# Two-layer transformer with differential attention, gated recurrence and gated feed-forward

A Trainium2 kernel in Tile, and a series of changes to it. Each change is traced through the code, then its result is given.

The kernel keeps the residual stream `xT` feature-major in SBUF and runs two layers: normalisation, projections, four recurrent heads (`hgrn_head`), four attention heads, a gated merge and a feed-forward block. Each fp32 operand of a projection is split into a high and a low `F32R` part, and `mm3` issues three matmuls per product into a PSUM bank, in most projections one of `pm`. A recurrent head builds its score matrix `A` from levels 64 down to 0, with factor tiles that share the four slots of tag `fac` and score banks that come from `pside`. Data dependencies, and the waits for a slot until every accessor of its earlier tile has finished, are generated from the tile accesses. `behind` and `tc.issue_after` add edges that fix only the order in which instructions are issued.

## The inputs

The reference program's inputs, by name, type and shape:

~~~text
x: float32 [1, 512, 1024]
positions: int32 [1, 512]
w_in: float32 [2, 1024, 6144]
da_lambda: float32 [2, 4, 64]
da_norm: float32 [2, 512]
hg_lb_logits: float32 [2, 2, 512]
hg_norm: float32 [2, 512]
w_a: float32 [2, 512, 1024]
w_b: float32 [2, 512, 1024]
w_o: float32 [2, 1024, 1024]
attn_norm: float32 [2, 1024]
ffn_norm: float32 [2, 1024]
w_gate: float32 [2, 1024, 2816]
w_up: float32 [2, 1024, 2816]
w_down: float32 [2, 2816, 1024]
final_norm: float32 [1024]
~~~

## The kernel

This version passes the check below.

~~~python
import math
from contextlib import ExitStack
import concourse.bass as bass
import concourse.tile as tile
from concourse import mybir
from concourse.masks import make_identity
from concourse._compat import with_exitstack
F32 = mybir.dt.float32
F32R = mybir.dt.float32r
I32 = mybir.dt.int32
I8 = mybir.dt.int8
AF = mybir.ActivationFunctionType
ALU = mybir.AluOpType
AX = mybir.AxisListType
PSUM = bass.MemoryType.PSUM
P = 128
D = 1024
DC = D // P
T = 512
TC = T // P
LAYERS = 2
HEADS = 4
FFN = 2816
FC = FFN // P
EPS = 1e-6
THETA = 500000.0
ROT = 16
FAC = 4
A_Q, A_K, A_V, B_Q, B_FF, B_FB, B_I, B_G, G_A, G_B = (
    0, 512, 1024, 1536, 2048, 2560, 3072, 3584, 4096, 5120)
V_ATT, V_FFN, V_DA, V_HG, V_LB = 0, 16, 32, 40, 48
def _bits(x, n):
    m, e = math.frexp(x)
    return math.ldexp(math.floor(m * (1 << n)), e - n)
@with_exitstack
def kernel_body(
    ctx: ExitStack,
    tc: tile.TileContext,
    x: bass.AP,
    small: bass.AP,
    positions: bass.AP,
    w_in: bass.AP,
    da_lambda: bass.AP,
    w_a: bass.AP,
    w_b: bass.AP,
    w_o: bass.AP,
    w_gate: bass.AP,
    w_up: bass.AP,
    w_down: bass.AP,
    final_norm: bass.AP,
    out: bass.AP,
):
    nc = tc.nc
    PE, DVE, ACT, POOL = nc.tensor, nc.vector, nc.scalar, nc.gpsimd
    load = nc.sync.dma_start
    urgent = tc.high_priority
    def act(o, i, func, bias=None, scale=None, accum=None):
        kw = {}
        if bias is not None:
            kw["bias"] = bias
        if scale is not None:
            kw["scale"] = scale
        if accum is not None:
            kw["accum_out"] = accum
        return ACT.activation(o, i, func, **kw)
    def tt(o, a, b, op):
        return DVE.tensor_tensor(o, a, b, op)
    def stt(o, a, s, b, op0, op1):
        return DVE.scalar_tensor_tensor(o, a, s, b, op0, op1)
    def tsc(o, a, s1, s2, op0, op1=None):
        if op1 is None:
            return DVE.tensor_scalar(o, a, s1, None, op0)
        return DVE.tensor_scalar(o, a, s1, s2, op0, op1)
    def split_act(src, hi, lo):
        return ACT.copy(hi, src), tt(lo, src, hi.bitcast(F32), ALU.subtract)
    def behind(ins, other):
        tc.add_manual_dep(ins.ins, other.ins.name,
                          mybir.DependencyInfo(mybir.DependencyClass.NoSync, mybir.DependencyReason.DATA),
                          reason="keep the tensor engine from waiting")
    cp = ctx.enter_context(tc.tile_pool(name="const", bufs=1))
    wp = ctx.enter_context(tc.tile_pool(name="wraw", bufs=2))
    hp = ctx.enter_context(tc.tile_pool(name="wsplit", bufs=3))
    pm = ctx.enter_context(tc.tile_pool(name="pmain", bufs=4, space=PSUM))
    pside = ctx.enter_context(tc.tile_pool(name="pside", bufs=4, space=PSUM))
    sm = ctx.enter_context(tc.tile_pool(name="small", bufs=2))
    def bank(name="s"):
        return pside.tile([P, T], F32, tag="s", name=name)
    def mbank(name="m"):
        return pm.tile([P, T], F32, tag="m", name=name)
    ident = cp.tile([P, P], F32, name="ident")
    make_identity(nc, ident)
    ones = cp.tile([P, P], F32, name="ones")
    DVE.memset(ones, 1.0)
    ones_r = cp.tile([P, P], F32R, name="ones_r")
    DVE.tensor_copy(ones_r, ones)
    fixed = cp.tile([P, 2], F32, name="fixed")
    eps, one = fixed[:, 0:1], fixed[:, 1:2]
    DVE.memset(eps, EPS)
    DVE.memset(one, 1.0)
    seg = cp.tile([P, 8 * 65], F32, name="seg")
    DVE.memset(seg, 1.0)
    DVE.memset(seg.rearrange("p (b c) -> p b c", c=65)[:, :, 0:1], 0.0)
    masks = cp.tile([P, 5, P], I8, name="masks")
    vecs = cp.tile([P, 64], F32, name="vecs")
    cos = cp.tile([P, TC, 8], F32, name="cos")
    sin = cp.tile([P, TC, 8], F32, name="sin")
    dcoef = cp.tile([P, LAYERS, 2], F32, name="dcoef")
    lbt = cp.tile([P, 8], F32, name="lbt")
    ln1m = cp.tile([P, 8], F32, name="ln1m")
    dgain = cp.tile([P, 8], F32, name="dgain")
    rcol = cp.tile([P, TC], F32, name="rcol")
    rcol8 = cp.tile([P, TC], F32, name="rcol8")
    xT = cp.tile([P, DC, T], F32, name="xT")
    hh = cp.tile([P, DC, T], F32R, tag="hh", name="hh")
    hl = cp.tile([P, DC, T], F32R, tag="hl", name="hl")
    rbc = cp.tile([P, T], F32, name="rbc")
    sacc = cp.tile([P, T], F32, name="sacc")
    def normed(src, c, gain):
        hi = act(hh[:, c, :], src, AF.Copy, scale=gain)
        return hi, stt(hl[:, c, :], src, gain, hh[:, c, :].bitcast(F32), ALU.mult, ALU.subtract)
    def squares(c, first):
        if first:
            act(sacc, xT[:, c, :], AF.Square)
        else:
            sq = sm.tile([P, T], F32, tag="sq", name="sq")
            act(sq, xT[:, c, :], AF.Square)
            tt(sacc, sacc, sq, ALU.add)
    def absorb(c, gain, first):
        normed(xT[:, c, :], c, gain)
        squares(c, first)
    def rsqrt_mean(o, ps, n):
        act(o, ps, AF.Ln, bias=eps, scale=1.0 / n)
        return act(o, o, AF.Exp, scale=-0.5)
    def row_scale(cols):
        sh = sm.tile([P, T], F32R, tag="sqh", name="sqh", bufs=1)
        sl = sm.tile([P, T], F32R, tag="sql", name="sql", bufs=1)
        _, mark = split_act(sacc, sh, sl)
        ps = bank("ssx")
        behind(PE.matmul(ps, ones_r, sh, start=True, stop=False), mark)
        PE.matmul(ps, ones_r, sl, start=False, stop=True)
        done = rsqrt_mean(rbc, ps, D)
        if cols:
            pt = bank("rt")
            for i in range(TC):
                PE.transpose(pt[:, i * P:(i + 1) * P], rbc[:, i * P:(i + 1) * P], ident)
            DVE.tensor_copy(rcol, pt.rearrange("p (i c) -> p i c", c=P)[:, :, 0])
            tsc(rcol8, rcol, 0.125, None, ALU.mult)
        return done
    def wload(src):
        _, k, c = src.shape
        raw = wp.tile([P, 2048], F32, tag="raw", name="raw")
        v = raw[:, :k * c].rearrange("p (k c) -> p k c", c=c)
        load(v, src)
        return v
    def wsplit(v):
        _, k, c = v.shape
        hi = hp.tile([P, 1024], F32R, tag="hi", name="hi")[:, :k * c].rearrange("p (k c) -> p k c", c=c)
        lo = hp.tile([P, 1024], F32R, tag="lo", name="lo")[:, :k * c].rearrange("p (k c) -> p k c", c=c)
        split_act(v, hi, lo)
        return hi, lo
    def rows(w, k0, nk, c0, n):
        return w[k0 * P:(k0 + nk) * P, c0:c0 + n].rearrange("(k p) c -> p k c", p=P)
    def mm3(ps, lh, ll, rh, rl, start, stop):
        PE.matmul(ps, lh, rh, start=start, stop=False)
        PE.matmul(ps, lh, rl, start=False, stop=False)
        PE.matmul(ps, ll, rh, start=False, stop=stop)
    def project_fm(w, cols, evac, k=DC, ah=None, al=None):
        ah = hh if ah is None else ah
        al = hl if al is None else al
        width = 2048 // k
        i = 0
        while i < len(cols):
            n = 1
            while n * P < width and i + n < len(cols) and cols[i + n] == cols[i] + n * P:
                n += 1
            with urgent():
                raw = wload(rows(w, 0, k, cols[i], n * P))
            for j in range(n):
                with urgent():
                    wh, wl = wsplit(raw[:, :, j * P:(j + 1) * P])
                ps = mbank()
                for c in range(k):
                    mm3(ps, wh[:, c, :], wl[:, c, :], ah[:, c, :], al[:, c, :], c == 0, c == k - 1)
                with urgent():
                    evac(i + j, ps)
            i += n
    def project_tm(w, c0, evac):
        ps = [mbank() for _ in range(TC)]
        for g in range(2):
            with urgent():
                raw = wload(rows(w, 4 * g, 4, c0, 512))
            for s in range(2):
                with urgent():
                    wh, wl = wsplit(raw[:, 2 * s:2 * s + 2, :])
                for t in range(TC):
                    for j in range(2):
                        c = 4 * g + 2 * s + j
                        tok = slice(t * P, (t + 1) * P)
                        mm3(ps[t], hh[:, c, tok], hl[:, c, tok], wh[:, j, :], wl[:, j, :],
                            c == 0, c == DC - 1)
        for t in range(TC):
            with urgent():
                evac(t, ps[t])
    lnexp = ACT.preload_act_table_set("natural_log_exp_and_others")
    for j in range(5):
        b = 1 << j
        m = masks[:, j, :]
        POOL.memset(m, 1)
        POOL.affine_select(out=m, in_=m, pattern=[[-b, P // b], [0, b]], base=0, channel_multiplier=1,
                           compare_op=ALU.is_ge, fill=0)
        POOL.affine_select(out=m, in_=m, pattern=[[b, P // b], [0, b]], base=b - 1, channel_multiplier=-1,
                           compare_op=ALU.is_ge, fill=0)
    with tc.tile_pool(name="init", bufs=1, reuse_waits="tile") as ip:
        posi = ip.tile([P, TC], I32, name="posi")
        lam = ip.tile([P, 512], F32, name="lam")
        raws = []
        with urgent():
            ACT.dma_start(vecs, small)
            for c in range(DC):
                if c % 4 == 0:
                    raw = wp.tile([P, 2048], F32, tag="raw", name="raw").rearrange("p (k d c) -> p k d c", k=4, d=2)
                load(xT[:, c, :], x[c * P:(c + 1) * P, :])
                src = w_in[0][c * P:(c + 1) * P, B_FF:B_FF + 2 * 512].rearrange("p (d c) -> p d c", d=2)[:, :, 0:2 * P]
                (ACT if c < 2 else nc.sync).dma_start(raw[:, c % 4], src)
                raws.append(raw[:, c % 4])
            load(posi, positions.rearrange("o (c p) -> p (o c)", p=P))
        load(lam, da_lambda.rearrange("l a b -> (l a b)").unsqueeze(0).to_broadcast([P, 512]))
        norms = []
        first = [mbank(), mbank(), bank("m"), bank("m")]
        for c in range(DC):
            with urgent():
                if c % 2 == 0:
                    hi, lo = [hp.tile([P, 1024], F32R, tag=tag, name=tag).rearrange("p (k d c) -> p k d c", k=2, d=2)
                              for tag in ("hi", "lo")]
                wh, wl = hi[:, c % 2], lo[:, c % 2]
                gain = vecs[:, V_ATT + c:V_ATT + c + 1]
                norms.append((act(hh[:, c, :], xT[:, c, :], AF.Copy, scale=gain), DVE.tensor_copy(wh, raws[c])))
                sq = sm.tile([P, T], F32, tag="sq", name="sq") if c else sacc
                norms.append((act(sq, xT[:, c, :], AF.Square),
                              stt(hl[:, c, :], xT[:, c, :], gain, hh[:, c, :].bitcast(F32), ALU.mult, ALU.subtract)))
                norms.append((None, tt(wl, raws[c], wh.bitcast(F32), ALU.subtract)))
                if c:
                    norms.append((None, tt(sacc, sacc, sq, ALU.add)))
            for i in range(4):
                cs = slice(i % 2 * P, (i % 2 + 1) * P)
                mm3(first[i], wh[:, i // 2, cs], wl[:, i // 2, cs], hh[:, c, :], hl[:, c, :], c == 0, c == DC - 1)
        with urgent():
            for j in range(2):
                queue = [n[j] for n in norms if n[j] is not None]
                for a, b in zip(queue, queue[1:]):
                    behind(b, a)
        with tc.issue_after(norms[-1][1].ins):
            lv = lam.rearrange("p (g j e) -> p g j e", j=2, e=64)
            lp = ip.tile([P, 4, 64], F32, name="lp")
            tt(lp, lv[:, :, 0, :], lv[:, :, 1, :], ALU.mult)
            ls = ip.tile([P, 4], F32, name="ls")
            DVE.tensor_reduce(ls, lp, AX.X, ALU.add)
            act(ls, ls, AF.Exp)
            for l in range(LAYERS):
                lam_init = 0.8 - 0.6 * math.exp(-0.3 * l)
                DVE.memset(dcoef[:, l, 0:1], 1.0)
                tt(dcoef[:, l, 1:2], ls[:, 2 * l + 1:2 * l + 2], ls[:, 2 * l:2 * l + 1], ALU.subtract)
                tsc(dcoef[:, l, 1:2], dcoef[:, l, 1:2], -lam_init, None, ALU.add)
                tsc(dgain[:, 4 * l:4 * l + 4], vecs[:, V_DA + 4 * l:V_DA + 4 * l + 4],
                    1.0 - lam_init, None, ALU.mult)
            lg = vecs[:, V_LB:V_LB + 16].rearrange("p (d l h) -> p d l h", d=2, l=2)
            sme = ip.tile([P, 2, 2, 4], F32, name="sme")
            smx = ip.tile([P, 2, 4], F32, name="smx")
            tt(smx, lg[:, :, 0, :], lg[:, :, 1, :], ALU.max)
            for l in range(2):
                tt(sme[:, :, l, :], lg[:, :, l, :], smx, ALU.subtract)
            sme_f = sme.rearrange("p d l h -> p (d l h)")
            act(sme_f, sme_f, AF.Exp)
            tt(smx, sme[:, :, 0, :], sme[:, :, 1, :], ALU.add)
            smx_f = smx.rearrange("p d h -> p (d h)")
            DVE.reciprocal(smx_f, smx_f)
            for l in range(2):
                tt(sme[:, :, l, :], sme[:, :, l, :], smx, ALU.mult)
            lbv = lbt.rearrange("p (d h) -> p d h", d=2)
            tt(lbv, sme[:, :, 0, :], sme[:, :, 1, :], ALU.add)
            tt(lbv, lbv, sme[:, :, 0, :], ALU.subtract)
            act(ln1m, lbt, AF.Ln, bias=one, scale=-1.0)
            scaled_in = row_scale(True)
            sins = []
            invf = ip.tile([P, 8], F32, name="invf")
            for i in range(8):
                DVE.memset(invf[:, i:i + 1], THETA ** (-2.0 * i / ROT))
            posf = ip.tile([P, TC], F32, name="posf")
            DVE.tensor_copy(posf, posi)
            ang = ip.tile([P, TC, 8], F32, name="ang")
            tt(ang, posf.unsqueeze(2).to_broadcast([P, TC, 8]),
               invf.unsqueeze(1).to_broadcast([P, TC, 8]), ALU.mult)
            ang = ang.rearrange("p a b -> p (a b)")
            magic = 1.5 * 2.0 ** 23
            tau = 2.0 * math.pi
            c1 = _bits(tau, 8)
            c2 = _bits(tau - c1, 8)
            c3 = _bits(tau - c1 - c2, 8)
            c4 = tau - c1 - c2 - c3
            lim = 3.1415925
            for dst, quarter in ((sin, 0.0), (cos, 0.25)):
                n = ip.tile([P, 32], F32, tag="n", name="n")
                nh = ip.tile([P, 32], F32, tag="nh", name="nh")
                r = ip.tile([P, 32], F32, tag="r", name="r")
                tsc(n, ang, 1.0 / tau, quarter, ALU.mult, ALU.add)
                tsc(n, n, magic, None, ALU.add)
                tsc(n, n, -magic, None, ALU.add)
                tsc(nh, n, 1.0 / 256, magic, ALU.mult, ALU.add)
                tsc(nh, nh, -magic, 256.0, ALU.add, ALU.mult)
                tt(n, n, nh, ALU.subtract)
                stt(r, nh, -c1, ang, ALU.mult, ALU.add)
                for part, c in ((n, c1), (nh, c2), (n, c2), (nh, c3), (n, c3), (nh, c4), (n, c4)):
                    stt(r, part, -c, r, ALU.mult, ALU.add)
                if quarter:
                    tsc(r, r, 0.5 * math.pi, None, ALU.add)
                tsc(r, r, lim, -lim, ALU.min, ALU.max)
                with tc.issue_after(scaled_in.ins):
                    sins.append(act(dst.rearrange("p a b -> p (a b)"), r, AF.Sin))
            with tc.issue_after(sins[-1].ins):
                lnexp = ACT.preload_act_table_set("natural_log_exp_and_others")
    def sigmoid(v):
        act(v, v, AF.Exp, scale=-1.0)
        act(v, v, AF.Ln, bias=one)
        return act(v, v, AF.Exp, scale=-1.0)
    def head_squares(ps):
        sq = sm.tile([P, T], F32, tag="sq", name="hsq")
        act(sq, ps, AF.Square)
        sh = sm.tile([P, T], F32R, tag="sqh", name="sqh", bufs=1)
        sl = sm.tile([P, T], F32R, tag="sql", name="sql", bufs=1)
        first = ACT.copy(sh, sq)
        tt(sl, sq, sh.bitcast(F32), ALU.subtract)
        return (ps, sq, sh, sl), first
    def head_norm(ps, sq, sh, sl, gain, mark):
        ss = bank("hss")
        mm = PE.matmul(ss, ones_r, sh, start=True, stop=False)
        if mark is not None:
            behind(mm, mark)
        PE.matmul(ss, ones_r, sl, start=False, stop=True)
        rsqrt_mean(sq, ss, P)
        stt(sq, ps, gain, sq, ALU.mult, ALU.mult)
        return sq
    def hgrn_head(l, h, q, z, sg, vB, oh, ol, hgp):
        flat = lambda v: v.rearrange("p d c -> p (d c)")
        blocks = lambda v: v.rearrange("p (b c) -> p b c", c=64)
        lk = hgp.tile([P, 2, T], F32, tag="lk", name="lk")
        cum = hgp.tile([P, 2, 8, 65], F32, tag="cum", name="cum")
        DVE.memset(cum[:, :, :, 0:1], 0.0)
        g16 = cum.rearrange("p d b c -> p (d b) c")[:, :, 1:65]
        lk16, z16 = blocks(flat(lk)), blocks(flat(z))
        act(lk, z, AF.Abs)
        act(lk, lk, AF.Exp, scale=-1.0)
        act(lk, lk, AF.Ln, bias=one)
        if l == 0:
            stt(g16, z16, 0.0, lk16, ALU.min, ALU.subtract)
            tt(lk16, g16, z16, ALU.subtract)
        else:
            stt(flat(lk), flat(z), 0.0, flat(lk), ALU.min, ALU.subtract)
            for d in range(2):
                col = slice(4 * d + h, 4 * d + h + 1)
                tsc(lk[:, d, :], lk[:, d, :], ln1m[:, col], None, ALU.add)
            act(g16, lk16, AF.Exp)
            for d in range(2):
                col = slice(4 * d + h, 4 * d + h + 1)
                act(cum[:, d, :, 1:65], cum[:, d, :, 1:65], AF.Ln, bias=lbt[:, col])
            tt(g16, g16, lk16, ALU.max)
            tt(lk, lk, z, ALU.subtract)
        kk = z
        act(kk, lk, AF.Exp)
        k0, k1 = kk[:, 0, :], kk[:, 1, :]
        tt(k0, k0, k1, ALU.add)
        ev = lambda v, i: v.rearrange("p b (c two) -> p b c two", two=2)[:, :, :, i]
        tt(ev(blocks(k1), 1), ev(blocks(lk[:, 0, :]), 0), ev(cum[:, 0, :, 1:65], 1), ALU.add)
        tt(ev(blocks(k1), 0), ev(blocks(lk[:, 1, :]), 1), ev(cum[:, 1, :, 1:65], 0), ALU.add)
        act(k1, k1, AF.Exp)
        tt(kk, kk, q.unsqueeze(1).to_broadcast([P, 2, T]), ALU.mult)
        for d in range(2):
            row = cum[:, d].rearrange("p b c -> p (b c)")
            DVE.tensor_tensor_scan(row, seg, row, 0.0, ALU.mult, ALU.add)
        cf, cb, xb = cum[:, 0, :, 1:65], cum[:, 1, :, 1:65], cum[:, 1, :, 0:64]
        af, ab = blocks(lk[:, 0, :]), blocks(lk[:, 1, :])
        tt(af, af, cf, ALU.subtract)
        tt(ab, ab, xb, ALU.add)
        tot = cum[:, :, :, 64]
        pre = sm.tile([P, 2, 4, 2], F32, tag="pre", name="pre")
        suf = sm.tile([P, 2, 4, 2], F32, tag="suf", name="suf")
        dec = sm.tile([P, 2, 4], F32, tag="dec", name="dec")
        t2 = tot.rearrange("p d (b two) -> p d b two", two=2)
        DVE.memset(pre[:, :, :, 0], 0.0)
        DVE.tensor_copy(pre[:, :, :, 1], t2[:, :, :, 0])
        DVE.tensor_copy(suf[:, :, :, 1], t2[:, :, :, 1])
        tt(suf[:, :, :, 0], t2[:, :, :, 0], t2[:, :, :, 1], ALU.add)
        def chunk_states(d):
            f = hgp.tile([P, 2, T], F32, tag="fac", name="fs", bufs=FAC)
            early, late = slice(0, 6), slice(2, 8)
            span = lambda v, r: v[:, d].rearrange("p b two -> p (b two)")[:, r].unsqueeze(2).to_broadcast([P, 6, 64])
            Q, K = blocks(f[:, 0, :]), blocks(f[:, 1, :])
            if d == 0:
                qr, kr = late, early
                tt(Q[:, qr], cf[:, qr], span(pre, qr), ALU.add)
                tt(K[:, kr], af[:, kr], span(suf, kr), ALU.add)
            else:
                qr, kr = early, late
                tt(Q[:, qr], span(suf, qr), xb[:, qr], ALU.subtract)
                tt(K[:, kr], ab[:, kr], span(pre, kr), ALU.add)
            act(Q[:, qr], Q[:, qr], AF.Exp)
            act(K[:, kr], K[:, kr], AF.Exp)
            qc, kc = slice(qr.start * 64, qr.stop * 64), kr.start // 2
            tt(f[:, 0, qc], f[:, 0, qc], q[:, qc], ALU.mult)
            return f, kc
        def turned(f, kc):
            pt = bank("kt")
            for i in range(3):
                c = (kc + i) * P
                PE.transpose(pt[:, i * P:(i + 1) * P], f[:, 1, c:c + P], ident)
            kt = hgp.tile([P, 3, P], F32, tag="kt", name="kt")
            return kt, ACT.copy(kt.rearrange("p i c -> p (i c)"), pt[:, :3 * P])
        def states(d, kt, kc, *marks):
            ps = bank("st")
            for i in range(3):
                mm = PE.matmul(ps[:, i * P:(i + 1) * P], kt[:, i, :], vB[:, kc + i, h * P:(h + 1) * P],
                               start=True, stop=True)
                for mark in marks:
                    behind(mm, mark)
            S = hgp.tile([P, 3, P], F32, tag=f"S{d}", name="S")
            order = (0, 1, 2) if d == 0 else (2, 1, 0)
            for n, i in enumerate(order):
                if n == 0:
                    DVE.tensor_copy(S[:, i, :], ps[:, i * P:(i + 1) * P])
                else:
                    stt(S[:, i, :], S[:, order[n - 1], :], dec[:, d, kc + i:kc + i + 1],
                        ps[:, i * P:(i + 1) * P], ALU.mult, ALU.add)
            return S
        def level(L):
            f = hgp.tile([P, 2, T], F32, tag="fac", name="fl", bufs=FAC)
            Q, K = blocks(f[:, 0, :]), blocks(f[:, 1, :])
            if L == 64:
                side = lambda v, i: v.rearrange("p (b two) c -> p b two c", two=2)[:, :, i]
                of, ob = [tot[:, d].rearrange("p (b two) -> p b two", two=2)[:, :, 0:1].to_broadcast([P, 4, 64])
                          for d in range(2)]
                act(side(Q, 1), side(cf, 1), AF.Exp)
                act(side(K, 1), side(ab, 1), AF.Exp)
                tt(side(Q, 0), ob, side(xb, 0), ALU.subtract)
                tt(side(K, 0), side(af, 0), of, ALU.add)
                act(side(Q, 0), side(Q, 0), AF.Exp)
                mark = act(side(K, 0), side(K, 0), AF.Exp)
            else:
                side = lambda v, i: v.rearrange("p b (n two c) -> p b n two c", two=2, c=L)[:, :, :, i]
                mid = lambda v: side(v, 0)[:, :, :, L - 1:L].to_broadcast([P, 8, 32 // L, L])
                of, ob = mid(cf), mid(cb)
                tt(side(Q, 1), side(cf, 1), of, ALU.subtract)
                tt(side(K, 1), side(ab, 1), ob, ALU.subtract)
                tt(side(Q, 0), ob, side(xb, 0), ALU.subtract)
                tt(side(K, 0), side(af, 0), of, ALU.add)
                mark = act(f, f, AF.Exp)
            tt(f[:, 0, :], f[:, 0, :], q, ALU.mult)
            return f[:, 1, :], f[:, 0, :], mark
        A = hgp.tile([P, TC, P], F32, tag="A", name="A")
        def scores(K, Q, mark):
            ps = bank("sc")
            for s in range(TC):
                c = slice(s * P, (s + 1) * P)
                mm = PE.matmul(ps[:, c], K[:, c], Q[:, c], start=True, stop=True)
                behind(mm, mark)
            return ps.rearrange("p (i c) -> p i c", c=P), mm
        def place(L, pv):
            if L == 64:
                ACT.copy(A, pv)
            elif L >= 16:
                for i in range(64 // L):
                    c = slice(i * 2 * L, (i + 1) * 2 * L)
                    ACT.copy(A[c, :, c], pv[c, :, c])
            else:
                j = (2 * L).bit_length() - 1 if L else 0
                DVE.copy_predicated(A, masks[:, j, :].unsqueeze(1).to_broadcast([P, TC, P]), pv)
        ff, fk = chunk_states(0)
        fb, bk = chunk_states(1)
        kf, _ = turned(ff, fk)
        kb, turn = turned(fb, bk)
        done = None
        for L in (64, 32, 16, 8, 4, 2):
            *kq, mark = level(L)
            if L == 32:
                behind(act(dec, suf[:, :, :, 0], AF.Exp), turn)
                S = [states(0, kf, fk, turn, mark), states(1, kb, bk, turn, mark)]
            if done is not None:
                place(done[0], scores(*done[1], mark)[0])
            done = (L, kq)
        kh = hgp.tile([P, 2, T], F32R, tag="fac", name="kh", bufs=FAC)
        kl = hgp.tile([P, 2, T], F32R, tag="fac", name="kl", bufs=FAC)
        mark = ACT.copy(kh, kk)
        tt(kl, kk, kh.bitcast(F32), ALU.subtract)
        pv, mark = scores(*done[1], mark)
        place(2, pv)
        for i in (1, 0):
            ps = bank("nr")
            behind(PE.matmul(ps, ones_r, kh[:, i, :], start=True, stop=False), mark)
            PE.matmul(ps, ones_r, kl[:, i, :], start=False, stop=True)
            place(i, ps.rearrange("p (i c) -> p i c", c=P))
        po = bank("po")
        last = None
        for c in range(TC):
            tok = slice(c * P, (c + 1) * P)
            terms = [(vB[:, c, h * P:(h + 1) * P], A[:, c, :])]
            if c < TC - 1:
                terms.insert(0, (S[1][:, c, :], fb[:, 0, tok]))
            if c > 0:
                terms.insert(0, (S[0][:, c - 1, :], ff[:, 0, tok]))
            for i, (a, b) in enumerate(terms):
                mm = PE.matmul(po[:, tok], a, b, start=i == 0, stop=i == len(terms) - 1)
                if last is not None:
                    behind(mm, last)
                last = mm
        g = V_HG + 4 * l + h
        parts, first = head_squares(po)
        with tc.issue_after(first.ins):
            mark = sigmoid(sg)
        o = head_norm(*parts, vecs[:, g:g + 1], mark)
        tt(o, o, sg, ALU.mult)
        split_act(o, oh, ol)
    def rope(v, tp):
        w = v.rearrange("p t (g e) -> p t g e", e=64)
        x1, x2 = w[:, :, :, 0:8], w[:, :, :, 8:16]
        cb = cos.unsqueeze(2).to_broadcast([P, TC, 8, 8])
        sb = sin.unsqueeze(2).to_broadcast([P, TC, 8, 8])
        tmp = tp.tile([P, 2, T], F32, tag="e", name="rp", bufs=2).rearrange("p a (b t g e) -> p (a b) t g e", b=2, t=TC, e=8)
        a, b, c, d = [tmp[:, i] for i in range(4)]
        tt(a, x1, cb, ALU.mult)
        tt(b, x2, sb, ALU.mult)
        tt(c, x2, cb, ALU.mult)
        tt(d, x1, sb, ALU.mult)
        tt(x1, a, b, ALU.subtract)
        tt(x2, c, d, ALU.add)
    def attention(l, aq, ak, avh, avl, oh, ol, ap):
        def operands(h):
            half = [slice(0, 64), slice(64, 128)]
            turned = []
            for src in (aq, ak):
                pt = bank("qkt")
                for t in range(TC):
                    PE.transpose(pt[:, t * P:(t + 1) * P], src[:, t, h * P:(h + 1) * P], ident)
                turned.append(pt)
            q2 = ap.tile([P, 2, T], F32R, tag="q2", name="q2", bufs=1)
            ka = ap.tile([P, 2, T], F32R, tag="ka", name="ka", bufs=1)
            kb = ap.tile([P, 2, T], F32R, tag="kb", name="kb", bufs=1)
            for pt, dst, swapped in ((turned[0], q2, None), (turned[1], ka, kb)):
                for c in range(2):
                    own, other = half[c], half[1 - c]
                    hi = dst[own, c, :]
                    ACT.copy(hi, pt[own, :])
                    mark = tt(dst[other, c, :], pt[own, :], hi.bitcast(F32), ALU.subtract)
                    if swapped is not None:
                        ACT.copy(swapped[other, c, :], pt[own, :])
                        mark = tt(swapped[own, c, :], pt[own, :], hi.bitcast(F32), ALU.subtract)
            return (q2, ka, kb), mark
        def exps(q2, ka, kb, t, mark):
            tok = slice(t * P, (t + 1) * P)
            nm = sm.tile([P, 2], F32, tag="nm", name="nm")
            den = sm.tile([P, 2], F32, tag="den", name="den")
            e = ap.tile([P, 2, T], F32, tag="e", name="e", bufs=2)
            ps = [bank("qk") for c in range(2)]
            for c in range(2):
                mm = PE.matmul(ps[c], q2[:, c, tok], ka[:, c, :], start=True, stop=False)
                if t == 0 and c == 0:
                    behind(mm, mark)
                PE.matmul(ps[c], q2[:, c, tok], kb[:, c, :], start=False, stop=True)
            for c in range(2):
                DVE.tensor_reduce(nm[:, c:c + 1], ps[c], AX.X, ALU.max, negate=True)
                mark = act(e[:, c, :], ps[c], AF.Exp, bias=nm[:, c:c + 1], accum=den[:, c:c + 1])
            return e, den, mark
        def weights(e, den):
            DVE.reciprocal(den, den)
            tt(den, den, dcoef[:, l, :], ALU.mult)
            tsc(e[:, 1, :], e[:, 1, :], den[:, 1:2], None, ALU.mult)
            return stt(e[:, 0, :], e[:, 0, :], den[:, 0:1], e[:, 1, :], ALU.mult, ALU.add)
        def values(h, wh, wl, mark):
            po = bank("ao")
            hc = slice(h * P, (h + 1) * P)
            for s in range(TC):
                if s == 0 and mark is not None:
                    behind(PE.matmul(po, avh[:, s, hc], wh[:, s, :], start=True, stop=False), mark)
                    PE.matmul(po, avh[:, s, hc], wl[:, s, :], start=False, stop=False)
                    PE.matmul(po, avl[:, s, hc], wh[:, s, :], start=False, stop=False)
                else:
                    mm3(po, avh[:, s, hc], avl[:, s, hc], wh[:, s, :], wl[:, s, :], s == 0, s == TC - 1)
            return head_squares(po)[0]
        def finish(h, parts, mark):
            o = head_norm(*parts, dgain[:, 4 * l + h:4 * l + h + 1], mark)
            split_act(o, oh[:, h, :], ol[:, h, :])
        todo = [(h, t) for h in range(HEADS) for t in range(TC)]
        ops, mark = operands(0)
        e, den, _ = exps(*ops, 0, mark)
        for n, (h, t) in enumerate(todo):
            mark = weights(e, den)
            if t == 0:
                if h:
                    parts = values(h - 1, wh, wl, mark)
                wh = ap.tile([P, TC, T], F32R, tag="wh", name="wh", bufs=1)
                wl = ap.tile([P, TC, T], F32R, tag="wl", name="wl", bufs=1)
            elif t == 1 and h:
                finish(h - 1, parts, mark)
            w, mark = e, None
            if n + 1 < len(todo):
                if t == TC - 1:
                    ops, mark = operands(h + 1)
                e, den, mark = exps(*ops, todo[n + 1][1], mark)
            pt = bank("wt")
            for s in range(TC):
                tr = PE.transpose(pt[:, s * P:(s + 1) * P], w[:, 0, s * P:(s + 1) * P], ident)
                if mark is not None:
                    behind(tr, mark)
            tok = slice(t * P, (t + 1) * P)
            split_act(pt.rearrange("p (s c) -> p s c", c=P), wh[:, :, tok], wl[:, :, tok])
        finish(HEADS - 1, values(HEADS - 1, wh, wl, None), None)
    last_silu = None
    for l in range(LAYERS):
        win = w_in[l]
        an = [vecs[:, V_FFN + 8 * l + c:V_FFN + 8 * l + c + 1] for c in range(DC)]
        with ExitStack() as mix:
            gp = mix.enter_context(tc.tile_pool(name=f"mix{l}", bufs=1, reuse_waits="tile"))
            obh = gp.tile([P, HEADS, T], F32R, tag="obh", name="obh")
            obl = gp.tile([P, HEADS, T], F32R, tag="obl", name="obl")
            aq = gp.tile([P, TC, 512], F32, name="aq")
            ak = gp.tile([P, TC, 512], F32, name="ak")
            gb = gp.tile([P, DC, T], F32, name="gb")
            def to_tm(dst, sc):
                return lambda t, ps: act(dst[:, t, :], ps, AF.Copy, scale=sc[:, t:t + 1])
            def scaled(dst):
                return lambda i, ps: tt(dst(i), ps, rbc, ALU.mult)
            def gate_b(i0):
                project_fm(win, [G_B + (i0 + i) * P for i in range(4)], scaled(lambda i: gb[:, i0 + i, :]))
                for i in range(i0, i0 + 4):
                    sigmoid(gb[:, i, :])
            with tc.tile_pool(name=f"hgrn{l}", bufs=2, reuse_waits="tile") as hgp:
                vB = hgp.tile([P, TC, 512], F32, name="vB", bufs=1)
                heads = {}
                def gates_in(h0):
                    for h in (h0, h0 + 1):
                        heads[h] = (hgp.tile([P, T], F32, tag="q", name="q"),
                                    hgp.tile([P, 2, T], F32, tag="z", name="z"),
                                    hgp.tile([P, T], F32, tag="sg", name="sg"))
                    if first:
                        with urgent():
                            for i, ps in enumerate(first):
                                scaled(lambda _: heads[i % 2][1][:, i // 2, :])(0, ps)
                        first.clear()
                    else:
                        for d, c0 in ((0, B_FF), (1, B_FB)):
                            project_fm(win, [c0 + h0 * P, c0 + (h0 + 1) * P],
                                       scaled(lambda i: heads[h0 + i][1][:, d, :]))
                    project_fm(win, [B_Q + h0 * P, B_Q + (h0 + 1) * P], scaled(lambda i: heads[h0 + i][0]))
                def gates_out(h0):
                    project_fm(win, [B_G + h0 * P, B_G + (h0 + 1) * P], scaled(lambda i: heads[h0 + i][2]))
                def run(h):
                    hgrn_head(l, h, *heads[h], vB, obh[:, h, :], obl[:, h, :], hgp)
                gates_in(0)
                project_tm(win, B_I, to_tm(vB, rcol))
                gates_out(0)
                with tc.issue_after(lnexp.ins):
                    run(0)
                run(1)
                project_tm(win, A_Q, to_tm(aq, rcol8))
                gates_in(2)
                gates_out(2)
                run(2)
                run(3)
                project_tm(win, A_K, to_tm(ak, rcol))
                gate_b(0)
            with tc.tile_pool(name=f"merge{l}", bufs=1, reuse_waits="tile") as gm, ExitStack() as late:
                oah = gm.tile([P, HEADS, T], F32R, name="oah")
                oal = gm.tile([P, HEADS, T], F32R, name="oal")
                avh = gm.tile([P, TC, 512], F32R, name="avh")
                avl = gm.tile([P, TC, 512], F32R, name="avl")
                def values(t, ps):
                    act(avh[:, t, :], ps, AF.Copy, scale=rcol[:, t:t + 1])
                    stt(avl[:, t, :], ps, rcol[:, t:t + 1], avh[:, t, :].bitcast(F32), ALU.mult, ALU.subtract)
                project_tm(win, A_V, values)
                with tc.tile_pool(name=f"attn{l}", bufs=1, reuse_waits="tile") as ap:
                    rope(aq, ap)
                    rope(ak, ap)
                    attention(l, aq, ak, avh, avl, oah, oal, ap)
                    gate_b(4)
                    project_fm(w_b[l], [i * P for i in range(DC)],
                               lambda i, ps: tt(gb[:, i, :], gb[:, i, :], ps, ALU.mult),
                               k=4, ah=obh, al=obl)
                    ga = [gp.tile([P, HEADS, T], F32, tag=tag, name="ga") for tag in ("obh", "obl")]
                    for j in range(2):
                        project_fm(win, [G_A + (4 * j + i) * P for i in range(4)], scaled(lambda i: ga[j][:, i, :]))
                        for i in range(4):
                            sigmoid(ga[j][:, i, :])
                mp = late.enter_context(tc.tile_pool(name=f"mrg{l}", bufs=1, reuse_waits="tile"))
                mh = mp.tile([P, DC, T], F32R, name="mh")
                ml = mp.tile([P, DC, T], F32R, name="ml")
                def merge(i, ps):
                    g = ga[i // 4][:, i % 4, :]
                    tt(g, g, ps, ALU.mult)
                    tt(gb[:, i, :], gb[:, i, :], g, ALU.add)
                    split_act(gb[:, i, :], mh[:, i, :], ml[:, i, :])
                project_fm(w_a[l], [i * P for i in range(DC)], merge, k=4, ah=oah, al=oal)
                def residual(i, ps):
                    tt(xT[:, i, :], xT[:, i, :], ps, ALU.add)
                    absorb(i, an[i], i == 0)
                project_fm(w_o[l], [i * P for i in range(DC)], residual, ah=mh, al=ml)
                row_scale(False)
        with tc.tile_pool(name=f"ffn{l}", bufs=2, reuse_waits="tile") as fp:
            gh = fp.tile([P, FC, T], F32R, name="gh", bufs=1)
            gl = fp.tile([P, FC, T], F32R, name="gl", bufs=1)
            for f0 in range(0, FC, 2):
                with urgent():
                    rg = wload(rows(w_gate[l], 0, DC, f0 * P, 256))
                    ru = wload(rows(w_up[l], 0, DC, f0 * P, 256))
                for f in (f0, f0 + 1):
                    c0 = slice((f - f0) * P, (f - f0 + 1) * P)
                    tmp = []
                    for raw in (rg, ru):
                        with urgent():
                            wh, wl = wsplit(raw[:, :, c0])
                        ps = mbank()
                        for c in range(DC):
                            mm3(ps, wh[:, c, :], wl[:, c, :], hh[:, c, :], hl[:, c, :], c == 0, c == DC - 1)
                        s = fp.tile([P, T], F32, tag=f"gu{len(tmp)}", name="gu")
                        with urgent():
                            tt(s, ps, rbc, ALU.mult)
                            if not tmp:
                                last_silu = act(s, s, AF.Silu)
                        tmp.append(s)
                    with urgent():
                        tt(tmp[0], tmp[0], tmp[1], ALU.mult)
                        split_act(tmp[0], gh[:, f, :], gl[:, f, :])
            with tc.issue_after(last_silu.ins):
                lnexp = ACT.preload_act_table_set("natural_log_exp_and_others")
            groups = [(0, 8), (8, 8), (16, 6)]
            if l < LAYERS - 1:
                nn = [vecs[:, V_ATT + 8 * (l + 1) + c:V_ATT + 8 * (l + 1) + c + 1] for c in range(DC)]
                for c0 in range(0, DC, 2):
                    ps = [mbank(), mbank()]
                    for k0, nk in groups:
                        with urgent():
                            raw = wload(rows(w_down[l], k0, nk, c0 * P, 256))
                        for j in range(2):
                            with urgent():
                                wh, wl = wsplit(raw[:, :, j * P:(j + 1) * P])
                            for k in range(nk):
                                f = k0 + k
                                mm3(ps[j], wh[:, k, :], wl[:, k, :], gh[:, f, :], gl[:, f, :],
                                    f == 0, f == FC - 1)
                    for j in range(2):
                        with urgent():
                            tt(xT[:, c0 + j, :], xT[:, c0 + j, :], ps[j], ALU.add)
                            absorb(c0 + j, nn[c0 + j], c0 + j == 0)
                with tc.issue_after(lnexp.ins):
                    row_scale(True)
            else:
                xt = cp.tile([P, TC, D], F32, tag="hh", name="xt")
                fng = cp.tile([P, D], F32, tag="hl", name="fng")
                load(fng, final_norm.unsqueeze(0).to_broadcast([P, D]))
                for t in range(TC):
                    for half in range(2):
                        pt = bank("xt")
                        for c in range(4):
                            PE.transpose(pt[:, c * P:(c + 1) * P],
                                         xT[:, 4 * half + c, t * P:(t + 1) * P], ident)
                        ACT.copy(xt[:, t, half * 512:(half + 1) * 512], pt)
                ps = [[mbank(), mbank()] if t < 2 else [bank(), bank()] for t in range(TC)]
                order = [(k, t, half) for k in range(FC - 3) for t in range(TC) for half in range(2)]
                order += [(k, t, half) for t in range(TC) for half in range(2) for k in range(FC - 3, FC)]
                sp = {}
                for k, t, half in order:
                    if k not in sp:
                        with urgent():
                            if k % 2 == 0:
                                raw = wload(rows(w_down[l], k, 2, 0, D))
                            sp[k] = wsplit(raw[:, k % 2:k % 2 + 1, :])
                    wh, wl = sp[k]
                    tok, cs = slice(t * P, (t + 1) * P), slice(half * 512, (half + 1) * 512)
                    mm3(ps[t][half], gh[:, k, tok], gl[:, k, tok], wh[:, 0, cs], wl[:, 0, cs],
                        k == 0, k == FC - 1)
                for t in range(TC):
                    ss = sm.tile([P, 2], F32, tag="fss", name="fss")
                    v = [xt[:, t, half * 512:(half + 1) * 512] for half in range(2)]
                    for half in range(2):
                        tt(v[half], v[half], ps[t][half], ALU.add)
                        sq = sm.tile([P, T], F32, tag="sq", name="sqf")
                        act(sq, v[half], AF.Square, accum=ss[:, half:half + 1])
                    tt(ss[:, 0:1], ss[:, 0:1], ss[:, 1:2], ALU.add)
                    for half in range(2):
                        tt(v[half], v[half], fng[:, half * 512:(half + 1) * 512], ALU.mult)
                    with tc.issue_after(lnexp.ins):
                        rsqrt_mean(ss[:, 0:1], ss[:, 0:1], D)
                    act(v[0], v[0], AF.Copy, scale=ss[:, 0:1])
                    tsc(v[1], v[1], ss[:, 0:1], None, ALU.mult)
                    for half in range(2):
                        load(out[0, t * P:(t + 1) * P, half * 512:(half + 1) * 512], v[half])
_INS = ['x', 'small', 'positions', 'w_in', 'da_lambda', 'w_a', 'w_b', 'w_o', 'w_gate', 'w_up', 'w_down', 'final_norm']
_OUTS = [((1, 512, 1024), 'float32')]
def _layout(inputs):
    import numpy as _np
    vectors = [_np.asarray(inputs[name]).reshape(-1, P) for name in (
        "attn_norm", "ffn_norm", "da_norm", "hg_norm", "hg_lb_logits")]
    return dict(inputs, x=_np.asarray(inputs["x"])[0].T, small=_np.concatenate(vectors).T)
def kernel(**inputs):
    import numpy as _np
    import concourse.bacc as _bacc
    import concourse.tile as _tile
    from concourse import mybir as _mybir
    from concourse.bass_utils import run_bass_kernel_spmd as _run
    nc = _bacc.Bacc("TRN2", target_bir_lowering=False, num_devices=1, dynamic_dma_scratch_size=1024)
    inputs = _layout(inputs)
    arrays, args = {}, []
    for name in _INS:
        a = _np.ascontiguousarray(inputs[name])
        arrays[f"in_{name}_dram"] = a
        args.append(nc.dram_tensor(f"in_{name}_dram", a.shape, _mybir.dt.from_np(a.dtype), kind="ExternalInput").ap())
    for i, (shape, dtype) in enumerate(_OUTS):
        dt = _mybir.dt.from_np(_np.dtype(dtype))
        args.append(nc.dram_tensor(f"out_{i}_dram", shape, dt, kind="ExternalOutput").ap())
    with _tile.TileContext(nc) as tc:
        kernel_body(tc, *args)
    r = _run(nc, [arrays], core_ids=[0])
    got = tuple(r.results[0][f"out_{i}_dram"] for i in range(len(_OUTS)))
    return got[0]
~~~

## The check

Each version is built for the chip and then run in the instruction-level simulator with its race detector on. The run must end, and the outputs must be finite and agree with the reference within bounds. A version can fail by a data race (a PSUM bank conflict among them), a semaphore race, a deadlock, NaN or inf, wrong values, a read of memory that it has not written, or a refusal by the build. The simulator fills memory that was never written with NaN and refuses most reads of bytes that still belong to an earlier tile. Tile gives a tile its slot at its first write; tiles of one tag take their slots in the order in which the code first writes them, while other ready work may be reordered; a deadlock over slots is found when the kernel is built.

## Change 1, to the kernel above

~~~diff
--- before.py
+++ after.py
@@ -471,7 +471,7 @@
                     ACT.copy(A[c, :, c], pv[c, :, c])
             else:
                 j = (2 * L).bit_length() - 1 if L else 0
-                DVE.copy_predicated(A, masks[:, j, :].unsqueeze(1).to_broadcast([P, TC, P]), pv)
+                return DVE.copy_predicated(A, masks[:, j, :].unsqueeze(1).to_broadcast([P, TC, P]), pv)
         ff, fk = chunk_states(0)
         fb, bk = chunk_states(1)
         kf, _ = turned(ff, fk)
@@ -483,13 +483,13 @@
                 behind(act(dec, suf[:, :, :, 0], AF.Exp), turn)
                 S = [states(0, kf, fk, turn, mark), states(1, kb, bk, turn, mark)]
             if done is not None:
-                place(done[0], scores(*done[1], mark)[0])
+                placed = place(done[0], scores(*done[1], mark)[0])
             done = (L, kq)
         kh = hgp.tile([P, 2, T], F32R, tag="fac", name="kh", bufs=FAC)
         kl = hgp.tile([P, 2, T], F32R, tag="fac", name="kl", bufs=FAC)
-        mark = ACT.copy(kh, kk)
-        tt(kl, kk, kh.bitcast(F32), ALU.subtract)
-        pv, mark = scores(*done[1], mark)
+        ACT.copy(kh, kk)
+        mark = tt(kl, kk, kh.bitcast(F32), ALU.subtract)
+        pv, _ = scores(*done[1], placed)
         place(2, pv)
         for i in (1, 0):
             ps = bank("nr")
~~~

The change makes `place` return its `DVE.copy_predicated`, queues the last `scores` behind that `placed`, and queues the `nr` matmuls behind the subtraction that writes `kl`. Two things are to be checked: whether `kl` can get its `fac` slot without waiting for any matmul queued behind its own write, and whether `placed` holds an instruction, not `None`, when the last `scores` uses it.

`fac` has `bufs=FAC`, four slots. `ff` and `fb` keep two of them until the `po` matmuls, so the six level tiles, `kh` and `kl` rotate through the other two. `kh` takes the slot of level 4, freed by the scores issued in the `L == 2` trip. `kl` takes the slot of level 2, whose last readers are the four matmuls of `scores(*done[1], placed)`. These are queued behind `placed`, a DVE copy that reads the level 4 score bank and a mask and writes `A`. The order is level 4 scores, `placed`, level 2 scores, the `kl` subtraction, then the `nr` matmuls behind `mark`. Every edge points forward.

`placed` is assigned in five trips, from `L == 32` to `L == 2`. The calls for 64, 32 and 16 run the `ACT.copy` branches and give `None`. The calls for 8 and 4 reach the `else` branch and return the `DVE.copy_predicated`. The assignment that remains is the one for 4, so `behind` receives an instruction.

Verdict: it passes the check.

Result: the version passed the check.

## Change 2, to the kernel above

~~~diff
--- before.py
+++ after.py
@@ -476,24 +476,28 @@
         fb, bk = chunk_states(1)
         kf, _ = turned(ff, fk)
         kb, turn = turned(fb, bk)
-        done = None
+        done = late = None
         for L in (64, 32, 16, 8, 4, 2):
             *kq, mark = level(L)
             if L == 32:
                 behind(act(dec, suf[:, :, :, 0], AF.Exp), turn)
                 S = [states(0, kf, fk, turn, mark), states(1, kb, bk, turn, mark)]
+            if late is not None:
+                late = place(*late)
             if done is not None:
-                place(done[0], scores(*done[1], mark)[0])
+                late = (done[0], scores(*done[1], mark)[0])
+                if done[0] >= 16:
+                    late = place(*late)
             done = (L, kq)
         kh = hgp.tile([P, 2, T], F32R, tag="fac", name="kh", bufs=FAC)
         kl = hgp.tile([P, 2, T], F32R, tag="fac", name="kl", bufs=FAC)
+        place(*late)
         mark = ACT.copy(kh, kk)
-        tt(kl, kk, kh.bitcast(F32), ALU.subtract)
-        pv, mark = scores(*done[1], mark)
-        place(2, pv)
+        turn = tt(kl, kk, kh.bitcast(F32), ALU.subtract)
+        place(2, scores(*done[1], mark)[0])
         for i in (1, 0):
             ps = bank("nr")
-            behind(PE.matmul(ps, ones_r, kh[:, i, :], start=True, stop=False), mark)
+            behind(PE.matmul(ps, ones_r, kh[:, i, :], start=True, stop=False), turn)
             PE.matmul(ps, ones_r, kl[:, i, :], start=False, stop=True)
             place(i, ps.rearrange("p (i c) -> p i c", c=P))
         po = bank("po")
@@ -638,15 +642,9 @@
                         heads[h] = (hgp.tile([P, T], F32, tag="q", name="q"),
                                     hgp.tile([P, 2, T], F32, tag="z", name="z"),
                                     hgp.tile([P, T], F32, tag="sg", name="sg"))
-                    if first:
-                        with urgent():
-                            for i, ps in enumerate(first):
-                                scaled(lambda _: heads[i % 2][1][:, i // 2, :])(0, ps)
-                        first.clear()
-                    else:
-                        for d, c0 in ((0, B_FF), (1, B_FB)):
-                            project_fm(win, [c0 + h0 * P, c0 + (h0 + 1) * P],
-                                       scaled(lambda i: heads[h0 + i][1][:, d, :]))
+                    for d, c0 in ((0, B_FF), (1, B_FB)):
+                        project_fm(win, [c0 + h0 * P, c0 + (h0 + 1) * P],
+                                   scaled(lambda i: heads[h0 + i][1][:, d, :]))
                     project_fm(win, [B_Q + h0 * P, B_Q + (h0 + 1) * P], scaled(lambda i: heads[h0 + i][0]))
                 def gates_out(h0):
                     project_fm(win, [B_G + h0 * P, B_G + (h0 + 1) * P], scaled(lambda i: heads[h0 + i][2]))
~~~

The change delays `place` for levels 8 and 4 by one step, queues the `nr` matmuls behind the `kl` subtraction, and projects the first `z` by `project_fm` in place of `first`. Two things are to be checked: whether every pending `late` score is placed into `A` once and in level order, and whether `kl` gets a `fac` slot without waiting for matmuls queued behind `turn`.

`place` ends without a value, so `late = place(*late)` stores `None`. In the trips 32, 16 and 8 the scores of 64, 32 and 16 meet `done[0] >= 16` and are placed at once. In trip 4 the scores of 8 stay in `late`; trip 2 places them before `late` takes the scores of 4. `place(*late)` after the loop writes level 4, and levels 2, 1 and 0 follow. That is eight placements from coarse to fine, each once. The masks need this order, because the blocks 16, 8 and 4 wide lie inside one another.

`fac` has four slots, two kept by `ff` and `fb` until `po`. `kh` takes the slot of level 4 after its scores. The scores of level 2 are queued behind `mark`, the `ACT.copy(kh, kk)`, and free the slot that `kl` needs. The subtraction `turn` then runs, and the `nr` matmuls stand behind it, so no edge returns to the scores.

`project_fm` writes the same halves of `heads[h][1]`, scaled by `rbc`, and the `first` banks, now unread, return their slots after their last matmuls.

Verdict: it passes the check.

Result: the version passed the check.

## Change 3, to the kernel above

~~~diff
--- before.py
+++ after.py
@@ -638,15 +638,9 @@
                         heads[h] = (hgp.tile([P, T], F32, tag="q", name="q"),
                                     hgp.tile([P, 2, T], F32, tag="z", name="z"),
                                     hgp.tile([P, T], F32, tag="sg", name="sg"))
-                    if first:
-                        with urgent():
-                            for i, ps in enumerate(first):
-                                scaled(lambda _: heads[i % 2][1][:, i // 2, :])(0, ps)
-                        first.clear()
-                    else:
-                        for d, c0 in ((0, B_FF), (1, B_FB)):
-                            project_fm(win, [c0 + h0 * P, c0 + (h0 + 1) * P],
-                                       scaled(lambda i: heads[h0 + i][1][:, d, :]))
+                    for d, c0 in ((0, B_FF), (1, B_FB)):
+                        project_fm(win, [c0 + h0 * P, c0 + (h0 + 1) * P],
+                                   scaled(lambda i: heads[h0 + i][1][:, d, :]))
                     project_fm(win, [B_Q + h0 * P, B_Q + (h0 + 1) * P], scaled(lambda i: heads[h0 + i][0]))
                 def gates_out(h0):
                     project_fm(win, [B_G + h0 * P, B_G + (h0 + 1) * P], scaled(lambda i: heads[h0 + i][2]))
~~~

The change drops the branch of `gates_in` that scaled the `first` banks into `z`, so that `project_fm` computes both directions for every head pair. Two things are to be checked: whether the `first` banks, now written but never read, still give their slots back to `pm` and `pside`, and whether `project_fm` fills the same `heads[h][1]` halves from the right columns.

`first` holds two `mbank()` tiles of `pm` and two `bank("m")` tiles of `pside`, each pool with four banks. Over eight chunks `mm3` puts 24 matmuls into each bank, and these matmuls are now its accessors. A slot returns when its accessors are done, so the `c == DC - 1` matmuls release all four; the Python list is no accessor. In the meantime `ssx` and `rt` have two free `pside` banks. A later accumulation group opens with `start=True`, and the Trainium skill's "PSUM — Partial Sum Buffer" states that such a first matmul overwrites its output elements, whatever the bank held.

For `h0` = 0 the calls pass columns 2048 and 2176, then 2560 and 2688. With `k` = 8 the width is 256, so each pair is one load. `evac(i + j, ps)` is called inside the loop while `d` has its current value, and fills `heads[0][1][:, d, :]` and `heads[1][1][:, d, :]`. The removed branch sent these columns there through `i % 2` and `i // 2`. Both forms multiply by `rbc`.

Verdict: it passes the check.

Result: the version passed the check.

## Change 4, on top of change 2

~~~diff
--- before.py
+++ after.py
@@ -389,6 +389,7 @@
         DVE.tensor_copy(pre[:, :, :, 1], t2[:, :, :, 0])
         DVE.tensor_copy(suf[:, :, :, 1], t2[:, :, :, 1])
         tt(suf[:, :, :, 0], t2[:, :, :, 0], t2[:, :, :, 1], ALU.add)
+        act(dec, suf[:, :, :, 0], AF.Exp)
         def chunk_states(d):
             f = hgp.tile([P, 2, T], F32, tag="fac", name="fs", bufs=FAC)
             early, late = slice(0, 6), slice(2, 8)
@@ -642,9 +643,15 @@
                         heads[h] = (hgp.tile([P, T], F32, tag="q", name="q"),
                                     hgp.tile([P, 2, T], F32, tag="z", name="z"),
                                     hgp.tile([P, T], F32, tag="sg", name="sg"))
-                    for d, c0 in ((0, B_FF), (1, B_FB)):
-                        project_fm(win, [c0 + h0 * P, c0 + (h0 + 1) * P],
-                                   scaled(lambda i: heads[h0 + i][1][:, d, :]))
+                    if first:
+                        with urgent():
+                            for i, ps in enumerate(first):
+                                scaled(lambda _: heads[i % 2][1][:, i // 2, :])(0, ps)
+                        first.clear()
+                    else:
+                        for d, c0 in ((0, B_FF), (1, B_FB)):
+                            project_fm(win, [c0 + h0 * P, c0 + (h0 + 1) * P],
+                                       scaled(lambda i: heads[h0 + i][1][:, d, :]))
                     project_fm(win, [B_Q + h0 * P, B_Q + (h0 + 1) * P], scaled(lambda i: heads[h0 + i][0]))
                 def gates_out(h0):
                     project_fm(win, [B_G + h0 * P, B_G + (h0 + 1) * P], scaled(lambda i: heads[h0 + i][2]))
~~~

The change adds an early `act(dec, ...)` after `suf` is filled, keeps the later one, and restores the branch that scales the `first` banks into `z`. Two things are to be checked: whether both writes of `dec` store the same value before `states` reads it, and whether `pside` has banks enough while `first` holds two and `late` keeps a score bank unplaced.

`suf[:, :, :, 0]` is filled by one `tt`, and the early `act(dec, ...)` follows it. The lines from there to the `L == 32` trip read `suf` through `span` in `chunk_states`. The second `act` applies `AF.Exp` to the same eight columns and writes the same `dec` tile, so it takes no further slot and stores equal values. It stands before both `states` calls, whose `stt` reads `dec`, and the data dependency puts that read after both writes.

`pside` has four banks: `first` holds two, and `row_scale` uses `ssx` and `rt`. The two are read by `scaled` in `gates_in(0)`, which needs `rbc` and the `z` tiles of heads 0 and 1, the two slots of that tag. They therefore return without waiting for a head.

In a head, level 8 stays in `late` until the `L == 2` trip places it, ahead of the scores of 4. Level 4 is placed ahead of the scores of 2. One bank is pending at a time, and placing it needs its scores, a mask and `A`.

Verdict: it passes the check.

Result: the version passed the check.

## Change 5, on top of change 3

~~~diff
--- before.py
+++ after.py
@@ -115,6 +115,7 @@
     hl = cp.tile([P, DC, T], F32R, tag="hl", name="hl")
     rbc = cp.tile([P, T], F32, name="rbc")
     sacc = cp.tile([P, T], F32, name="sacc")
+    ready = {}
     def normed(src, c, gain):
         hi = act(hh[:, c, :], src, AF.Copy, scale=gain)
         return hi, stt(hl[:, c, :], src, gain, hh[:, c, :].bitcast(F32), ALU.mult, ALU.subtract)
@@ -213,43 +214,45 @@
     with tc.tile_pool(name="init", bufs=1, reuse_waits="tile") as ip:
         posi = ip.tile([P, TC], I32, name="posi")
         lam = ip.tile([P, 512], F32, name="lam")
-        raws = []
+        chunks = lambda c, n: load(xT[:, c:c + n, :], x[c * P:(c + n) * P, :].rearrange("(c p) t -> p c t", p=P))
+        scale = lambda c, n: norms.extend(normed(xT[:, i, :], i, vecs[:, V_ATT + i:V_ATT + i + 1])
+                                          for i in range(c, c + n))
+        norms = []
         with urgent():
             ACT.dma_start(vecs, small)
-            for c in range(DC):
-                if c % 4 == 0:
-                    raw = wp.tile([P, 2048], F32, tag="raw", name="raw").rearrange("p (k d c) -> p k d c", k=4, d=2)
-                load(xT[:, c, :], x[c * P:(c + 1) * P, :])
-                src = w_in[0][c * P:(c + 1) * P, B_FF:B_FF + 2 * 512].rearrange("p (d c) -> p d c", d=2)[:, :, 0:2 * P]
-                (ACT if c < 2 else nc.sync).dma_start(raw[:, c % 4], src)
-                raws.append(raw[:, c % 4])
+            first = [wp.tile([P, 2048], F32, tag="raw", name="raw")[:, :DC * P].rearrange("p (k c) -> p k c", c=P)
+                     for _ in range(2)]
+            chunks(0, 1)
+            load(first[0][:, 0:4, :], rows(w_in[0], 0, 4, B_FF, P))
+            load(first[0][:, 4:8, :], rows(w_in[0], 4, 4, B_FF, P))
+            chunks(1, 2)
+            chunks(3, 2)
+            load(first[1], rows(w_in[0], 0, DC, B_FF + P, P))
+            chunks(5, 3)
             load(posi, positions.rearrange("o (c p) -> p (o c)", p=P))
         load(lam, da_lambda.rearrange("l a b -> (l a b)").unsqueeze(0).to_broadcast([P, 512]))
-        norms = []
-        first = [mbank(), mbank(), bank("m"), bank("m")]
-        for c in range(DC):
-            with urgent():
-                if c % 2 == 0:
-                    hi, lo = [hp.tile([P, 1024], F32R, tag=tag, name=tag).rearrange("p (k d c) -> p k d c", k=2, d=2)
-                              for tag in ("hi", "lo")]
-                wh, wl = hi[:, c % 2], lo[:, c % 2]
-                gain = vecs[:, V_ATT + c:V_ATT + c + 1]
-                norms.append((act(hh[:, c, :], xT[:, c, :], AF.Copy, scale=gain), DVE.tensor_copy(wh, raws[c])))
-                sq = sm.tile([P, T], F32, tag="sq", name="sq") if c else sacc
-                norms.append((act(sq, xT[:, c, :], AF.Square),
-                              stt(hl[:, c, :], xT[:, c, :], gain, hh[:, c, :].bitcast(F32), ALU.mult, ALU.subtract)))
-                norms.append((None, tt(wl, raws[c], wh.bitcast(F32), ALU.subtract)))
-                if c:
-                    norms.append((None, tt(sacc, sacc, sq, ALU.add)))
-            for i in range(4):
-                cs = slice(i % 2 * P, (i % 2 + 1) * P)
-                mm3(first[i], wh[:, i // 2, cs], wl[:, i // 2, cs], hh[:, c, :], hl[:, c, :], c == 0, c == DC - 1)
         with urgent():
-            for j in range(2):
-                queue = [n[j] for n in norms if n[j] is not None]
-                for a, b in zip(queue, queue[1:]):
-                    behind(b, a)
+            for i in range(2):
+                ready[B_FF + i * P] = [hp.tile([P, 1024], F32R, tag=tag, name=tag).rearrange("p (k c) -> p k c", c=P)
+                                       for tag in ("hi", "lo")]
+            def split(i, k0, n):
+                hi, lo = ready[B_FF + i * P]
+                k = slice(k0, k0 + n)
+                norms.append(split_act(first[i][:, k, :], hi[:, k, :], lo[:, k, :]))
+            split(0, 0, 4)
+            scale(0, 2)
+            split(0, 4, 4)
+            scale(2, 2)
+            split(1, 0, 4)
+            scale(4, 2)
+            split(1, 4, 4)
+            scale(6, 2)
+            for a, b in zip(norms, norms[1:]):
+                for j in range(2):
+                    behind(b[j], a[j])
         with tc.issue_after(norms[-1][1].ins):
+            for c in range(DC):
+                squares(c, c == 0)
             lv = lam.rearrange("p (g j e) -> p g j e", j=2, e=64)
             lp = ip.tile([P, 4, 64], F32, name="lp")
             tt(lp, lv[:, :, 0, :], lv[:, :, 1, :], ALU.mult)
@@ -389,6 +392,7 @@
         DVE.tensor_copy(pre[:, :, :, 1], t2[:, :, :, 0])
         DVE.tensor_copy(suf[:, :, :, 1], t2[:, :, :, 1])
         tt(suf[:, :, :, 0], t2[:, :, :, 0], t2[:, :, :, 1], ALU.add)
+        act(dec, suf[:, :, :, 0], AF.Exp)
         def chunk_states(d):
             f = hgp.tile([P, 2, T], F32, tag="fac", name="fs", bufs=FAC)
             early, late = slice(0, 6), slice(2, 8)
@@ -480,7 +484,6 @@
         for L in (64, 32, 16, 8, 4, 2):
             *kq, mark = level(L)
             if L == 32:
-                behind(act(dec, suf[:, :, :, 0], AF.Exp), turn)
                 S = [states(0, kf, fk, turn, mark), states(1, kb, bk, turn, mark)]
             if done is not None:
                 place(done[0], scores(*done[1], mark)[0])
~~~

The change rewrites the initial loads, splits the first `B_FF` weights into `ready` without using them, runs `squares` after the norms, and writes `dec` once, right after `suf`. Two things are to be checked: whether the `hi`, `lo` and `raw` tiles, split but never multiplied, release their slots, and whether the `behind` chain over `norms` agrees with the data and slot dependencies on ACT and DVE.

The two `raw` tiles fill that tag's two slots, and `ready` takes two of three slots each of `hi` and `lo`. The accessors of `raw` are its loads and the two `split_act` calls per tile; `hi` is written by `ACT.copy` and read by the subtraction, and `lo` is written by the subtraction. The slots return after `split(0, 4, 4)` and `split(1, 4, 4)`, since a dictionary entry is no accessor. `project_fm` then loads and splits `B_FF` for itself.

`norms` holds 12 pairs, four from `split` and eight from `normed`, each an ACT instruction and a DVE instruction. `zip` gives 11 edges per engine in the order of the code. A DVE half reads `hi` or `hh` from its own ACT half; an ACT half reads loaded `raw`, `xT` or `vecs`. Data edges thus run from ACT to DVE, and queue edges run forward. The loads cover chunks 0, 1–2, 3–4 and 5–7, all eight.

The single `act(dec, ...)` precedes the `states` calls that read it.

Verdict: it passes the check.

Result: the version passed the check.

## Change 6, on top of change 1

~~~diff
--- before.py
+++ after.py
@@ -489,7 +489,7 @@
         kl = hgp.tile([P, 2, T], F32R, tag="fac", name="kl", bufs=FAC)
         ACT.copy(kh, kk)
         mark = tt(kl, kk, kh.bitcast(F32), ALU.subtract)
-        pv, _ = scores(*done[1], placed)
+        pv, mark = scores(*done[1], mark)
         place(2, pv)
         for i in (1, 0):
             ps = bank("nr")
~~~

The change queues the last `scores` behind the subtraction that writes `kl` instead of behind `placed`, and queues the `nr` matmuls behind the last of those score matmuls. Two things are to be checked: whether `kl` can get one of the `FAC` slots of `fac` before the last `scores` has read the level 2 factors, and whether the `nr` matmuls still follow the writes of `kh` and `kl`.

`fac` has four slots. `ff` and `fb` occupy two until the `po` matmuls. `kh` takes the slot of level 4, freed by the scores in the `L == 2` trip. The factors of level 2 hold the fourth, so `kl` must wait for one of these four tiles.

The level 2 tile is released after the four matmuls of `scores(*done[1], mark)`. Each has `behind(mm, mark)`, and `mark` is now `tt(kl, kk, kh.bitcast(F32), ALU.subtract)`, the first write of `kl`. The subtraction waits for the slot, the slot for the matmuls, and the matmuls for the subtraction. The other slots stay shut as well: `kh` is read by that subtraction and by the `nr` matmuls, queued behind the last score matmul. The last readers of `ff` and `fb` are `po` matmuls that `last` chains behind a matmul reading `A`, which needs `place(2, pv)`.

The `nr` matmuls read `kh` and `kl`, so data orders them after both writes, but they are never reached. Head 0 cannot finish, and the build stops in a deadlock over `fac`.

Verdict: it deadlocks.

Result: the version deadlocked.

~~~text
DeadlockException: Deadlock detected!
Tile fng_11189 (needed by I-11190, InstDMACopy from kernel.py::755) is waiting for a slot of tag 'hl' of pool 'const' (bufs=1); all of that tag's slots are held by hl_100.
Tile pre_1642 (needed by I-1645, InstMemset from kernel.py::388) is waiting for a slot of tag 'pre' (without tag= or offset=, a tile's tag is its name) of pool 'small' (bufs=2); all of that tag's slots are held by pre_1451, pre_882.
Tile cum_1625 (needed by I-1626, InstMemset from kernel.py::347) is waiting for a slot of tag 'cum' (without tag= or offset=, a tile's tag is its name) of pool 'hgrn0' (bufs=2); all of that tag's slots are held by cum_1434, cum_865.
[cut]
~~~
